# A change to a kernel

A Trainium2 kernel in raw Bass. Each change is traced through the code before it is run; then its result is given, and at the end why.

## The inputs

From the reference program:

~~~python
D_MODEL = 1024
BATCH = 1
SEQ = 256
DEPTH = 1
DEC_BATCH = 8
DEC_SEQ = 8
PAST_LEN = 1024
PAGE_SIZE = 128
HEAD_DIM = 64
N_HEADS = D_MODEL // HEAD_DIM
A_HEADS = N_HEADS // 2
B_HEADS = N_HEADS - A_HEADS
B_KV_HEADS = 2
B_GROUP = B_HEADS // B_KV_HEADS
A_PATTERNS = ((128, 1), (512, 4), (2048, 16))
A_BUF_MAX = 2048
CMP_LEN = 32
CMP_STRIDE = 16
CMP_HID = 256
SEL_BLOCK = 64
SEL_TOPN = 16
WIN = 512
BAND_BLOCK = 128
SEL_QBLOCK = 16
ROPE_THETA = 500000.0
ROT_DIM = HEAD_DIM // 4
ATTN_SCALE = HEAD_DIM ** -0.5
PEER_HEADS = 8
PEER_KEYS = 128
PEER_EXPERTS = PEER_KEYS * PEER_KEYS
PEER_DK = 256
PEER_TOPK = 16
PEER_CHUNK = 256
LN_EPS = 1e-5
DN_ALPHA = (2 * DEPTH) ** 0.25
DN_BETA = (8 * DEPTH) ** -0.25
PROJ_SIZES = (A_HEADS * HEAD_DIM,) * 3 + (B_HEADS * HEAD_DIM,) + (B_KV_HEADS * HEAD_DIM,) * 6 + (3 * B_HEADS,)
PROJ_DIM = sum(PROJ_SIZES)
kernel_name = 'hymba_longnet_nsa_peer'
~~~

The reference program's inputs, by name, type and shape:

~~~text
x_prompt: float32 [1, 256, 1024]
x_sample: float32 [8, 8, 1024]
cache_a_k: float32 [1, 8, 1024, 8, 64]
cache_a_v: float32 [1, 8, 1024, 8, 64]
cache_cmp_k: float32 [1, 80, 128, 2, 64]
cache_cmp_v: float32 [1, 80, 128, 2, 64]
cache_sel_k: float32 [1, 80, 128, 2, 64]
cache_sel_v: float32 [1, 80, 128, 2, 64]
cache_win_k: float32 [1, 8, 512, 2, 64]
cache_win_v: float32 [1, 8, 512, 2, 64]
page_table: int32 [8, 8]
w_in: float32 [1, 1024, 2840]
w_o: float32 [1, 1024, 1024]
cmp_pe_k: float32 [1, 32, 64]
cmp_w1_k: float32 [1, 2048, 256]
cmp_w2_k: float32 [1, 256, 64]
cmp_pe_v: float32 [1, 32, 64]
cmp_w1_v: float32 [1, 2048, 256]
cmp_w2_v: float32 [1, 256, 64]
ln1_g: float32 [1, 1024]
ln1_b: float32 [1, 1024]
ln2_g: float32 [1, 1024]
ln2_b: float32 [1, 1024]
peer_wq: float32 [1, 1024, 2048]
peer_k1: float32 [1, 8, 128, 128]
peer_k2: float32 [1, 8, 128, 128]
peer_u: float32 [1, 16384, 1024]
peer_v: float32 [1, 16384, 1024]
~~~

## The kernel

This version passes the check below. Parts that the changes do not touch are left out, as marked.

~~~python
from contextlib import ExitStack
import numpy as np
import concourse.bass as bass
from concourse import mybir
F32 = mybir.dt.float32
F32R = mybir.dt.float32r
BF16 = mybir.dt.bfloat16
I32 = mybir.dt.int32
U32 = mybir.dt.uint32
ALU = mybir.AluOpType
ACT = mybir.ActivationFunctionType
AX = mybir.AxisListType
class Names:
    pass
P = 128
D = 1024
# ... lines 17 to 19 left out
NT = 8
ROWS = SEQ + NB * NT
TILES = 3
RT = [P, P, NB * NT]
# ... lines 24 to 30 left out
ROT = HD // 4
HALF = ROT // 2
# ... lines 33 to 49 left out
BIG_LOW = 2 * KVH * 16 * HD
# ... lines 51 to 54 left out
def project_block(nc, d, t, s):
    with ExitStack() as ctx:
# ... lines 57 to 61 left out
        low = t.big[0:64, BIG_LOW:BIG_LOW + 512]
# ... lines 63 to 81 left out
        def _(sp):
# ... lines 83 to 100 left out
            for i in range(TILES):
                sp.dma_start(d.o_kv[P * i:P * i + RT[i], :], hk[0:RT[i], i, 512:1024]).then_inc(s["out_kv"], 16)
# ... lines 103 to 112 left out
            for i in range(TILES):
                sp.dma_start(d.o_av[P * i:P * i + RT[i], :], hk[0:RT[i], i, 0:512]).then_inc(s["out0"], 16)
            sp.wait_ge(s["gate"], 2)
            sp.dma_start(d.gate_rows, t.gates[0:RT[2], 2, :]).then_inc(s["out0"], 16)
            sp.wait_ge(s["out0"], 16 * 10)
        @block.tensor
        def _(pe):
            def turn(i):
                pe.wait_ge(s["c0"], 32)
                pe.wait_ge(s["roped"], i + 1)
                for g in range(5):
                    u = 5 * i + g
                    if u >= 2:
                        pe.wait_ge(s["turned_out"], u - 1)
                    for c in range(4 if g < 4 else 2):
                        mm = pe.transpose(pt[u % 2][:, c, 0:RT[i]], hr[i][0:RT[i], (4 * g + c) * P:(4 * g + c + 1) * P],
                                          ident[0:RT[i], 0:RT[i]])
                    mm.then_inc(s["turned"], 1)
                    if 8 <= u < 12:
                        turn_prompt((u - 8) // KVH, u % KVH)
# ... lines 133 to 155 left out
        def _(act):
            def evac(n):
                if n:
                    act.wait_ge(s["evac"], 3 * n)
                for i in range(TILES):
# ... lines 161 to 164 left out
                    if i == 2:
                        c = WCOLS[n]
                        act.activation(low[:, 0:c], ps[3 * (n % 2) + 2][64:P, 0:c], ACT.Copy).then_inc(s["h_low"], 1)
# ... lines 168 to 172 left out
            for u, (n, x) in enumerate(steps):
# ... lines 174 to 181 left out
                act.activation(wh[:, u % 2, 0:c], w[u % 3][:, 0:c], ACT.Copy).then_inc(s["w_hi"], 1)
# ... lines 183 to 190 left out
            act.activation(t.gates[:, 0:2, :], hk[:, 0:2, HK_GL:HK_W], ACT.Exp, scale=-1.0).then_inc(s["gate_e"], 1)
            act.activation(t.gates[0:RT[2], 2, :], hk[0:RT[2], 2, HK_GL:HK_W], ACT.Exp, scale=-1.0).then_inc(s["gate_e"], 1)
        @block.vector
        def _(ve):
            cos = lambda i: c0[:, P + HALF * i:P + HALF * (i + 1)]
            sin = lambda i: c0[:, P + HALF * (TILES + i):P + HALF * (TILES + i + 1)]
            def split(u):
# ... lines 198 to 206 left out
                ve.tensor_tensor(wl[:, u % 2, 0:c], w[u % 3][:, 0:c], wh[:, u % 2, 0:c].bitcast(F32), ALU.subtract).then_inc(s["w_lo"], 1)
            def turned_out(i):
                for g in range(5):
                    u, n = 5 * i + g, 4 if g < 4 else 2
                    ve.wait_ge(s["turned"], u + 1)
                    ve.tensor_copy(TT[:, 4 * g:4 * g + n, P * i:P * i + RT[i]], pt[u % 2][:, 0:n, 0:RT[i]]).then_inc(s["turned_out"], 1)
# ... lines 213 to 218 left out
            def turn_rope(i):
# ... lines 220 to 224 left out
                x1, x2 = z[:, :, 0:HALF], z[:, :, HALF:ROT]
# ... lines 226 to 233 left out
                ve.tensor_tensor(x1, rt[0:r, 0], rt[0:r, 1], ALU.subtract).then_inc(s["rope_c"], 1)
                ve.tensor_tensor(x2, rt[0:r, 2], rt[0:r, 3], ALU.add).then_inc(s["roped"], 1)
# ... lines 236 to 250 left out
            for a in g2:
                ve.tensor_scalar(a, a, 1.0, None, ALU.add).then_inc(s["gate_a"], 1)
# ... lines 253 to 283 left out
def load_cmp_pages(eng, t, d, s, slot, first, places=range(PAGES)):
    for p in places:
        r = eng.value_load(t.ptab[0:1, bass.ds(first + p, 1)], min_val=0, max_val=79)
        eng.dma_start(t.cpg[:, slot, p % PAGES].rearrange("p a k r g -> p (a k r g)"),
                      d.cmp_pool[bass.ds(r, 1)].rearrange("a p n -> p (a n)")).then_inc(s[f"cmp_pg{slot}"], 16)
def compress_block(nc, d, t, s):
    with ExitStack() as ctx:
        sb = lambda n, sh, dt=F32: ctx.enter_context(nc.sbuf_tensor(n, sh, dt))
        hid = sb("cmp_hidden", [P, 2, 2, KVH, NC_ALL])
        bias = sb("cmp_bias", [P, 2, 2])
# ... lines 294 to 350 left out
        def _(act):
            for u, (b, a) in enumerate(units):
# ... lines 353 to 358 left out
                for h in range(2):
                    act.activation(hid[:, u % 2, h, :, 0:n], ph[u % 2][:, h, :, 1:1 + n], ACT.Gelu_apprx_tanh,
                                   bias=bias[:, a, h:h + 1]).then_inc(s["cmp_gelu"], 1)
        @block.vector
        def _(ve):
            for u, (b, a) in enumerate(units):
                ve.wait_ge(s["cmp_hid"], u + 1)
                ve.sem_inc(s["cmp_slot_free"], 1)
                if b == 0:
                    ve.tensor_copy(bias[:, a, :], ph[u % 2][:, :, 0, 1 + PE_BLOCK]).then_inc(s["cmp_bias"], 1)
# ... lines 369 to 398 left out
NSEL = 17
def attention_block(nc, d, t, s, front):
    with ExitStack() as ctx:
# ... lines 402 to 429 left out
        x1 = wk[0:64, 512:512 + NB * NSEL]
# ... lines 431 to 438 left out
        bank = lambda i: t.psum[:, i]
        KINDS = ["A", "cmp", "sel", "win"]
        units = [(i, c, k) for i in range(2) for c in range(4) for k in KINDS]
        NU = len(units)
# ... lines 443 to 450 left out
        def _(sp):
            for b in range(NB):
# ... lines 453 to 459 left out
                for p in range(PAGES):
                    r = sp.value_load(t.ptab[0:1, b * PAGES + p:b * PAGES + p + 1], min_val=0, max_val=79)
                    sp.dma_start(pg[:, q, p].rearrange("p a n -> p (a n)"),
                                 d.sel_pool[bass.ds(r, 1)].rearrange("a p n -> p (a n)")).then_inc(s[f"ld_pg{q}"], 16)
# ... lines 464 to 476 left out
        def _(gp):
            for done in front.values():
                gp.sem_clear(done)
# ... lines 480 to 494 left out
        def _(pe):
# ... lines 496 to 549 left out
            pe.matmul(bank(7)[0:64, 0:NB * NSEL], ca[0:64, CA_GS:CA_GS + 64], x1[:], start=True, stop=True).then_inc(s["i_mm"], 1)
# ... lines 551 to 577 left out
            def turn(b, n):
                w = 4 * b + n
                pe.wait_ge(s["s_exp"], 3 * b + (1 if n < 2 else 3))
                if w >= 2:
                    pe.wait_ge(s["s_turned_out"], w - 1)
                o = bank(3 + w % 2)
                a, z = sA[:, b % 2, :], sB[:, b % 2, :]
                id64 = ident[0:64, 0:64]
                if n < 2:
                    for j in range(4):
                        mm = pe.transpose(o[:, j * P:(j + 1) * P], a[:, 4 * n + j:PAST:8], ident)
                elif n == 2:
                    for j in range(8):
                        mm = pe.transpose(o[:, j * 64:(j + 1) * 64], z[:, SS + j * P:SS + (j + 1) * P], id64)
                else:
                    for j in range(4):
                        pe.transpose(o[:, j * 64:(j + 1) * 64], z[:, SW + j:SW + 512:4], id64)
                    pe.transpose(o[0:NT, 256:320], z[:, SS + PAST:SS + NKA], id64)
                    pe.transpose(o[0:NT, 320:384], z[:, SW + 512:SW + NKW], id64)
                    mm = pe.transpose(o[0:NT, 384:512], a[:, PAST:NKA], ident)
                mm.then_inc(s["s_turned"], 1)
            def values(b):
# ... lines 600 to 638 left out
        def _(act):
# ... lines 640 to 646 left out
            def p_out(u):
# ... lines 648 to 653 left out
                act.activation(dst, src, ACT.Copy).then_inc(s["p_turned_out"], 1)
            def p_OT(u):
                i, c, k = units[u]
                act.wait_ge(s["p_pv"], u + 1)
                act.activation(OT[:, c + (0 if k == "A" else 4), P * i:P * i + P], bank(6 + (k != "A"))[:, 0:P], ACT.Copy).then_inc(s["p_OT"], 1)
# ... lines 659 to 668 left out
            act.activation(pcT[:].rearrange("p b r -> p (b r)"), bank(1)[0:NC_S, :], ACT.Copy).then_inc(s["i_pc"], 1)
            def s_exp(b, n):
# ... lines 671 to 677 left out
                act.activation(v, v, ACT.Exp, bias=z[:, 0:1], accum_out=z[:, 1:2]).then_inc(s["s_exp"], 1)
# ... lines 679 to 717 left out
        def _(ve):
# ... lines 719 to 752 left out
            def p_weigh(u):
# ... lines 754 to 761 left out
                if k != "A":
# ... lines 763 to 765 left out
                    ve.tensor_tensor(z, z, gate, ALU.mult).then_inc(s["p_fac"], 1)
# ... lines 767 to 780 left out
            ve.wait_ge(s["p_pv"], NU)
            over = lambda z: z.unsqueeze(2).broadcast_to([64, NB, NC_S])
            ve.wait_ge(s["i_mm"], 1)
            ve.tensor_scalar(pc[:].rearrange("p b n -> p (b n)"), bank(0)[0:64, 0:NB * NC_S], SCALE, None, ALU.mult).then_inc(s["i_dve"], 1)
# ... lines 785 to 787 left out
            ve.tensor_tensor(pc[:], pc[:], over(cst[:, 0]), ALU.add).then_inc(s["i_pc"], 1)
            ve.wait_ge(s["i_pc"], 3)
            ve.tensor_reduce(cst[:, 1], pc[:], AX.X, ALU.add).then_inc(s["i_dve"], 1)
# ... lines 791 to 793 left out
            ve.tensor_tensor(pc[:], pc[:], over(cst[:, 1]), ALU.mult).then_inc(s["i_pc"], 1)
            ve.wait_ge(s["i_mm"], 3)
            ve.tensor_copy(x1[:], bank(2)[0:64, 0:NB * NSEL]).then_inc(s["i_pc"], 1)
            ve.wait_ge(s["i_mm"], 4)
            ve.tensor_scalar(imp[:], bank(7)[0:64, 0:NB * NSEL].rearrange("p (b j) -> p b j", j=NSEL)[:, :, 14:0:-1], -1.0, None, ALU.mult).then_inc(s["i_sel"], 1)
# ... lines 799 to 810 left out
            ve.tensor_scalar(pen[:, :, 1:15], pen[:, :, 1:15], NEG, None, ALU.mult).then_inc(s["i_pen"], 1)
# ... lines 812 to 821 left out
            def normed(b):
# ... lines 823 to 827 left out
                ve.tensor_tensor(stB[:, b, :, 3], stB[:, b, :, 2], gs[:, b, 1:3], ALU.mult).then_inc(s["s_fac"], 1)
# ... lines 829 to 833 left out
                ve.tensor_scalar(z, o[0:64, P:2 * P], gs[:, b, 0:1], None, ALU.mult).then_inc(s["s_branch"], 1)
                ve.tensor_scalar(oA[:, q, :], o[:, 0:P], stA[:, b, 2:3], None, ALU.mult)
                ve.wait_ge(s["s_branch"], 2 * b + 1)
                ve.scalar_tensor_tensor(z, o[0:64, 2 * P:3 * P], stB[:, b, 0, 3:4], z, ALU.mult, ALU.add).then_inc(s["s_branch"], 1)
                ve.wait_ge(s["s_branch"], 2 * b + 2)
                ve.scalar_tensor_tensor(z, o[0:64, 3 * P:4 * P], stB[:, b, 1, 3:4], z, ALU.mult, ALU.add).then_inc(s["s_normed"], 1)
            for b in range(NB):
# ... lines 841 to 847 left out
                for x in range(2):
                    ve.wait_ge(s["s_scores"], chunk(b, 1 + x) + 1)
                    c = slice(512 * x, 512 * (x + 1))
# ... lines 851 to 857 left out
                for x in range(2):
                    ve.wait_ge(s["s_scores"], chunk(b, 4 + x) + 1)
                    m = pen[:, b, 8 * x:8 * x + 8].unsqueeze(2).broadcast_to([64, 8, 64])
                    read(ve.scalar_tensor_tensor(z[:, SS + 512 * x:SS + 512 * (x + 1)].rearrange("p (j n) -> p j n", n=64),
                                                 bank(chunk(b, 4 + x) % 3)[0:64].rearrange("p (j n) -> p j n", n=64), SCALE, m, ALU.mult, ALU.add))
# ... lines 863 to 865 left out
NH = 8
HH = 2 * NH
TOPK = 16
PAIRS = [TOPK // (a + 1) for a in range(8)]
POFF = [sum(PAIRS[:a]) for a in range(9)]
# ... lines 871 to 881 stand in the diff
            ve.scalar_tensor_tensor(y[:, c], x[:, c], ALPHA, self.psum(i, h), ALU.mult, ALU.add).then_inc(s["ln_sum"], 1)
        for h in range(2):
            ve.wait_ge(s["ln_sum"], 2 * T + h + 1)
            if h == 0 and T:
                ve.wait_ge(s["ln_mean"], T)
            ve.bn_stats(bn[0:r, 6 * h:6 * h + 6], y[:, 512 * h:512 * (h + 1)]).then_inc(s["ln_st"], 1)
        ve.wait_ge(s["ln_st"], 2 * T + 2)
        ve.bn_aggr(mv[0:r, i, 0:2], bn[0:r, :]).then_inc(s["ln_mean"], 1)
# ... lines 890 to 918 stand in the diff
        pe.wait_ge(s["hp_out"], n - 1)
    for k in range(KD):
        mm = pe.matmul(t.psum[:, 5 + 2 * m, 0:SEQ], u[:, k * P:(k + 1) * P], t.xT[:, k, 0:SEQ], start=(k == 0), stop=(k == KD - 1))
    mm.then_inc(s["hp_mm"], 1)
def early_out(act, d, t, s, n, m, stored=None):
# ... lines 924 to 926 left out
    act.activation(t.hp[:, m], t.psum[:, 5 + 2 * m, 0:SEQ], ACT.Copy).then_inc(s["hp_out"], 1)
    act.wait_ge(s["hp_out"], n + 1)
    act.dma_start(d.early[bass.ds(n, 1)].rearrange("a p r -> p (a r)"), t.hp[:, m]).then_inc(s[f"st_h{m}"], 16)
def route_block(nc, d, t, s):
    with ExitStack() as ctx:
        sb = lambda n, sh, dt=F32: ctx.enter_context(nc.sbuf_tensor(n, sh, dt))
        wo = t.big[:].rearrange("p (k n) -> p k n", k=KD)
        xr = sb("x_rows", [P, TILES, D])
        ln = sb("ln1", [P, 2, D])
# ... lines 936 to 958 left out
        ii = sb("ids_int", [P, 2, SEQ], I32)
        ui = sb("row_ids_int", [P, 64], I32)
        bn = sb("ln1_bn", [P, 12])
        mv = sb("ln1_mv", [P, TILES, 4])
        io = sb("iota_pairs", [P, NPAIR])
# ... lines 964 to 970 stand in the diff
        after_unit = {4: 0, 5: 1, 6: 2}
        def load_early(sp, n):
            sp.dma_start(t.big[:, n % 4 * D:(n % 4 + 1) * D], d.peer_u[4 * n]).then_inc(s[f"ld_p{n % 4}"], 16)
        @block.sync
        def _(sp):
            for i in range(TILES):
                sp.dma_start(xr[0:RT[i], i, :], d.x_rows[P * i:P * i + RT[i], :]).then_inc(s["ld_xr"], 16)
            sp.dma_start(ln[:, 0, :], d.ln1_g.partition_broadcast(P)).then_inc(s["ld_xr"], 16)
            sp.dma_start(ln[:, 1, :], d.ln1_b.partition_broadcast(P)).then_inc(s["ld_xr"], 16)
            sp.dma_start(io[:], d.iota_pairs).then_inc(s["ld_ky"], 16)
            sp.dma_start(ky[:], d.peer_keys).then_inc(s["ld_ky"], 16)
            for j in range(HH):
                if j >= 4:
                    sp.wait_ge(s["q_mm"], j - 3)
                if j == 8:
                    sp.wait_ge(s["o_mm"], TILES)
# ... lines 987 to 989 left out
            sp.wait_ge(s["ln_l"], TILES)
            sp.wait_ge(s["ln_r"], TILES)
            sp.dma_start(t.x1[64:P, 2, :], t.x1[0:64, 2, :]).then_inc(s["x1_twice"], 16)
            sp.dma_start(t.big[:, BIG_IOTA:BIG_IOTA + P], d.iota).then_inc(s["iota_in"], 16)
            sp.dma_start(t.big[:, 4 * D:5 * D], d.ln2_g.partition_broadcast(P)).then_inc(s["ld_ln2"], 16)
            sp.dma_start(t.big[:, 5 * D:6 * D], d.ln2_b.partition_broadcast(P)).then_inc(s["ld_ln2"], 16)
            for n in range(4, EARLY_R):
# ... lines 997 to 999 left out
        def _(pe):
            def early(n):
                pe.wait_ge(s[f"ld_p{n % 4}"], 16 * (n // 4 + 1))
                early_hidden(pe, t, s, n, n % 2, t.big[:, n % 4 * D:(n % 4 + 1) * D])
            for i in range(TILES):
                r = slice(P * i, P * i + RT[i])
                for h in range(2):
                    for k in range(KD):
                        if i == 0 and h == 0 and k % 4 == 0:
                            pe.wait_ge(s[f"ld_wo{k // 4}"], 32)
                        mm = pe.matmul(bank(2 * i + h)[0:RT[i], :], OT[:, k, r], wo[:, k, 512 * h:512 * (h + 1)],
                                       start=(k == 0), stop=(k == KD - 1))
                mm.then_inc(s["o_mm"], 1)
            for x in range(2 * TILES):
                i = x // 2
                pe.wait_ge(s["ln_r" if x % 2 else "ln_l"], i + 1)
                if x >= 2:
                    pe.wait_ge(s["x_out"], x - 1)
                for y in range(4):
                    k = 4 * (x % 2) + y
                    mm = pe.transpose(bank(6 + x % 2)[:, y * P:y * P + RT[i]], x1[0:RT[i], i, k * P:(k + 1) * P], ident[0:RT[i], 0:RT[i]])
# ... lines 1021 to 1023 left out
            for g in range(4):
# ... lines 1025 to 1032 left out
                for i, l in by_group[g]:
# ... lines 1034 to 1036 left out
                    for j in range(4):
                        for r0, q in ([(0, 4 * l + j)] if i < 2 else [(0, 4 * l + j), (64, 4 * l + 8 + j)]):
                            mm = pe.matmul(bank(2 + u % 2)[r0:r0 + RT[i], j * P:(j + 1) * P], qT[:, q, P * i:P * i + RT[i]], ky[:, q, :],
# ... lines 1040 to 1043 left out
            for n in range(len(after_unit), EARLY_R):
                early(n)
            pe.wait_ge(s["hp_out"], EARLY_R)
            pe.wait_ge(s["id_sum"], len(units))
            pe.wait_ge(s["g_fin"], 1)
            for i in range(2):
                h = slice(8 * i, 8 * i + 8)
# ... lines 1051 to 1054 left out
        def _(act):
            for i in range(TILES):
                norm.root(act, i)
                norm.scale(act, i)
            for x in range(2 * TILES):
                i, c = x // 2, 4 * (x % 2)
                act.wait_ge(s["x_turn"], x + 1)
                act.activation(xT[:, c:c + 4, P * i:P * i + RT[i]], bank(6 + x % 2).rearrange("p (c q) -> p c q", q=P)[:, :, 0:RT[i]],
                               ACT.Copy).then_inc(s["x_out"], 1)
            act.wait_ge(s["x_out"], 6)
            for g in range(4):
                for j in range(4 * g, 4 * g + 4):
                    act.wait_ge(s["q_mm"], j + 1)
                    act.activation(qT[:, j, :], bank(j % 2)[:, 0:ROWS], ACT.Copy).then_inc(s["q_out"], 1)
                for x in by_group[g]:
                    u = units.index(x)
# ... lines 1071 to 1073 left out
                    act.activation(sc[:, u % 3], bank(2 + u % 2).rearrange("p (j n) -> p j n", n=P), ACT.Copy).then_inc(s["sc_out"], 1)
                    if u in after_unit:
                        early_out(act, d, t, s, after_unit[u], after_unit[u] % 2)
                if g == 0:
                    act.activation(t.x1h[:], xT[:, :, 0:SEQ], ACT.Copy).then_inc(s["x_hi"], 1)
            for n in range(len(after_unit), EARLY_R):
                early_out(act, d, t, s, n, n % 2)
            act.wait_ge(s["g_sub"], 1)
            act.activation(bv[:], bv[:], ACT.Exp).then_inc(s["g_exp"], 1)
        @block.gpsimd
# ... lines 1084 to 1090 stand in the diff
                y = v[:, q].rearrange("p (h e) k -> p h e k", e=2)
                gp.wait_ge(s["top2"], 4 * (u + 1))
                if u:
                    gp.wait_ge(s["bei"], 2 * u)
                for a in range(8):
                    n, o = PAIRS[a], POFF[a]
                    gp.tensor_tensor(cv[:, :, o:o + n], y[:, :, 1, 0:n], y[:, :, 0, a].unsqueeze(2).broadcast_to([P, 2, n]), ALU.add)
                gp.tensor_tensor(cv[:, :, POFF[8]:NPAIR], y[:, :, 0, 8:16], y[:, :, 1, 0].unsqueeze(2).broadcast_to([P, 2, 8]), ALU.add)\
# ... lines 1099 to 1103 left out
                gp.tensor_scalar(i128[:, q], z[:, :, 0, :], float(P), None, ALU.mult).then_inc(s["pr128"], 1)
                gp.wait_ge(s["pr128"], u + 1)
                for a in range(8):
                    n, o = PAIRS[a], POFF[a]
                    gp.tensor_tensor(ci[:, q, :, o:o + n], z[:, :, 1, 0:n], i128[:, q, :, a].unsqueeze(2).broadcast_to([P, 2, n]), ALU.add)
                gp.tensor_tensor(ci[:, q, :, POFF[8]:NPAIR], i128[:, q, :, 8:16], z[:, :, 1, 0].unsqueeze(2).broadcast_to([P, 2, 8]), ALU.add)\
# ... lines 1110 to 1114 left out
                gp.tensor_tensor(pi[:, q].rearrange("p h k n -> p h n k"), eq[:, q], ci[:, q].unsqueeze(3).broadcast_to([P, 2, NPAIR, TOPK]), ALU.mult).then_inc(s["id_mul"], 1)
                if u == 0:
                    gp.wait_ge(s["x_hi"], 1)
                    gp.tensor_tensor(t.x1l[:], xT[:, :, 0:SEQ], t.x1h[:].bitcast(F32), ALU.subtract).then_inc(s["x_lo"], 1)
        @block.vector
        def _(ve):
            ve.wait_ge(s["ld_ky"], 32)
            ve.tensor_copy(iop[:], io[:].unsqueeze(2).broadcast_to([P, NPAIR, TOPK])).then_inc(s["g_den"], 1)
            ve.wait_ge(s["g_den"], 1)
            ve.wait_ge(s["ld_xr"], 80)
            for i in range(TILES):
# ... lines 1126 to 1133 stand in the diff
                    ve.max(vals(j)[:, 0:8], src(j)).then_inc(s[a], 1)
                ve.wait_ge(s[a], base + n)
                for j in range(n):
                    ve.max_index(idxs(j)[:, 0:8], vals(j)[:, 0:8], src(j))
                    ve.match_replace(src2(j), vals(j)[:, 0:8], src(j), LOW).then_inc(s[b], 1)
                ve.wait_ge(s[b], base + n)
# ... lines 1140 to 1144 left out
            def ids_of(u):
                ve.wait_ge(s["id_mul"], u + 1)
                ve.tensor_reduce(ids[:, head(u):head(u) + 2], pi[:, u % 2], AX.X, ALU.add).then_inc(s["id_sum"], 1)
# ... lines 1148 to 1173 left out
            ve.tensor_tensor(bv[:], bv[:], over(den[:, 1]), ALU.subtract).then_inc(s["g_sub"], 1)
            ve.wait_ge(s["g_exp"], 1)
            ve.tensor_reduce(den[:, 0], bv[:], AX.X, ALU.add).then_inc(s["g_den"], 1)
# ... lines 1177 to 1179 left out
            ve.tensor_tensor(bv[:], bv[:], over(den[:, 0]), ALU.mult).then_inc(s["g_fin"], 1)
# ... lines 1181 to 1204 left out
NE = 128
GT = 8
GRP = 64
HWC = TILES * P
assert ROWS + RT[2] == HWC
BIG_HG = 6 * D
BIG_IOTA = BIG_HG + 4 * SEQ
UN = 4
UP = 8
NS = NB * NT
def expert_block(nc, d, t, s):
    with ExitStack() as ctx:
        sb = lambda n, sh, dt=F32: ctx.enter_context(nc.sbuf_tensor(n, sh, dt))
        W = sb("gate_matrix", [P, 2, NE, GRP])
        Wt = sb("gate_tile", [P, 2, P])
        us = t.big[:, 0:2 * D].rearrange("p (s n) -> p s n", s=2)
        vs = t.big[:, 2 * D:4 * D].rearrange("p (s n) -> p s n", s=2)
        ln = t.big[:, 4 * D:6 * D].rearrange("p (s n) -> p s n", s=2)
        uh, ul = sb("u_hi", [P, 2, D], F32R), sb("u_lo", [P, 2, D], F32R)
        with ExitStack() as only:
            A = only.enter_context(nc.sbuf_tensor("gated_i1", [P, 2, GT, P], F32))
            up = only.enter_context(nc.sbuf_tensor("early_u", [P, 2, D], F32))
        vh, vl = sb("v_hi", [P, 2, D], F32R), sb("v_lo", [P, 2, D], F32R)
# ... lines 1228 to 1230 left out
        E = t.OT[:].rearrange("p k n -> p (k n)")[:, 0:2 * GT * NE].rearrange("p (s r j) -> p s r j", s=2, r=GT)
        iof = t.big[:, BIG_IOTA:BIG_IOTA + P]
        gr = sb("gathered", [P, 4, D])
        junk = sb("products", [P, D], BF16)
        none = junk[:, 0:512]
        h4 = sb("sample_h4", [P, UN])
        hs = sb("sample_h", [P, 64])
        half_sums = t.OT[:].rearrange("p k n -> p (k n)")
        acc, low = half_sums[:, 0:D], half_sums[0:64, D:2 * D]
        bn = sb("ln2_bn", [P, 12])
        mv = sb("ln2_mv", [P, TILES, 4])
        block = ctx.enter_context(nc.Block())
        bank = lambda i: t.psum[:, i]
        slot = lambda q: t.psum[:, 2 * q:2 * q + 2].rearrange("p b n -> p (b n)")
# ... lines 1245 to 1255 stand in the diff
        def _(sp):
            def load_u(n, p, m):
                sp.wait_ge(s["u_lo"], n - 1)
                sp.dma_start(us[:, m], d.peer_u[bass.ds(p, 1)].rearrange("a p n -> p (a n)")).then_inc(s[f"ld_u{m}"], 16)
            def load_v(p, m):
                sp.wait_ge(s["v_lo"], p - 1)
                sp.dma_start(vs[:, m], d.peer_v[bass.ds(p, 1)].rearrange("a p n -> p (a n)")).then_inc(s[f"ld_v2{m}"], 16)
            def load_w(p, m):
                sp.wait_ge(s["hw"], p + 1)
                sp.dma_start(Wt[:, m], d.gate_w[bass.ds(p, 1)].rearrange("a p r -> p (a r)")).then_inc(s[f"ld_w{m}"], 16)
            def load_h(e, m):
                sp.dma_start(t.hp[:, m], d.early[bass.ds(e, 1)].rearrange("a p r -> p (a r)")).then_inc(s[f"ld_h{m}"], 16)
# ... lines 1268 to 1271 left out
            for g in range(2):
                sp.wait_ge(s["W_out"], STEPS * (g + 1) + 2)
                for x in range(4):
                    n = slice(32 * x, 32 * (x + 1))
# ... lines 1276 to 1285 left out
            def body(i, k, left):
                p = i * UP + k
                if left > 2:
                    load_w(p + 2, k % 2)
                    load_v(p + 2, k % 2)
                n = i * 6 + plain(k)
                if k % 4 == 0 and left > 8:
                    sp.wait_ge(s["hw"], p + 3)
                    load_h(i * 2 + (k // 4 + 2), k // 4)
                elif k % 4 and left > 4 + (k % 4 == 3):
                    load_u(n + 4, p + (5 if k % 4 < 3 else 6), plain(k) % 2)
            with sp.Fori(0, POS - 1) as i:
                for k in range(UP):
# ... lines 1299 to 1308 stand in the diff
        def _(pe):
            pe.sem_inc(s["c_mm"], 2)
            pe.sem_inc(s["y_mm"], 1)
            def product1(n, q):
                pe.wait_ge(s["u_lo"], n + 1)
                pe.wait_ge(s["gelu"], n)
                for k in range(KD):
                    kc = slice(k * P, (k + 1) * P)
                    pe.matmul(H[:, 0:SEQ], uh[:, q, kc], x1h[:, k, :], start=(k == 0), stop=False)
                    pe.matmul(H[:, 0:SEQ], uh[:, q, kc], x1l[:, k, :], start=False, stop=False)
                    mm = pe.matmul(H[:, 0:SEQ], ul[:, q, kc], x1h[:, k, :], start=False, stop=(k == KD - 1))
                mm.then_inc(s["h_mm"], 1)
            def product2(p, q, stop):
                pe.wait_ge(s["hw_lo"], p + 3)
                pe.wait_ge(s["v_lo"], p + 1)
                for i in range(2):
                    r = slice(i * P, (i + 1) * P)
                    for x, (a, b) in enumerate(((hwh, vh), (hwh, vl), (hwl, vh))):
                        for h in range(2):
                            mm = pe.matmul(bank(2 * i + h), a[:, q, r], b[:, q, 512 * h:512 * (h + 1)], start=False,
                                           stop=stop and x == 2, skip_group_check=True)
                    if stop:
                        mm.then_inc(s["y_done"], 1)
                if not stop:
                    mm.then_inc(s["y_mm"], 1)
            def gate_rows(c, q):
# ... lines 1335 to 1337 left out
                for r in range(GT):
                    mm = pe.matmul(out[:, r * NE:(r + 1) * NE], A[:, q, r, :], E[:, q, r, :], start=True, stop=True)
                mm.then_inc(s["c_mm"], 1)
            for g in range(GROUPS):
                with pe.Fori(0, STEPS // 4) as i:
                    for x in range(2):
                        for q in range(2):
                            gate_rows(i * 4 + (STEPS * g + 2 * x + q), q)
                        pe.wait_ge(s[f"ld_e{x}"], i * 16 + (32 * g + 16))
                        early_hidden(pe, t, s, i * 2 + (EARLY_R + 4 * g + x), x, up[:, x])
                if g == 1:
                    pe.wait_ge(s["u_lo"], 1)
                    for k in range(KD):
                        kc = slice(k * P, (k + 1) * P)
                        pe.matmul(H[:, 0:SEQ], uh[:, 0, kc], x1h[:, k, :], start=(k == 0), stop=False)
                        pe.matmul(H[:, 0:SEQ], uh[:, 0, kc], x1l[:, k, :], start=False, stop=False)
                        mm = pe.matmul(H[:, 0:SEQ], ul[:, 0, kc], x1h[:, k, :], start=False, stop=(k == KD - 1))
                    mm.then_inc(s["h_mm"], 1)
            product1(1, 1)
            pe.wait_ge(s["zero"], 1)
            pe.wait_ge(s["W_out"], GROUPS * STEPS + 2)
# ... lines 1359 to 1370 stand in the diff
                    product1(NU - 6 + plain(k) + 2, plain(k) % 2)
        @block.scalar
        def _(act):
            act.sem_inc(s["W_out"], 2)
            def u_hi(q, w):
                act.wait_ge(s[f"ld_u{q}"], w)
                act.activation(uh[:, q], us[:, q], ACT.Copy).then_inc(s["u_hi"], 1)
            def v_hi(p, q):
                act.wait_ge(s[f"ld_v2{q}"], (p - q) * 8 + 16)
                act.wait_ge(s["y_mm"], p + 1)
                act.activation(vh[:, q], vs[:, q], ACT.Copy).then_inc(s["v_hi"], 1)
            def W_out(c, g, r, q):
                act.wait_ge(s["c_mm"], c + 3)
                act.activation(W[:, g % 2, :, bass.ds(r, GT)], slot(q).rearrange("p (r j) -> p j r", j=NE), ACT.Copy)\
# ... lines 1385 to 1388 left out
            def hidden_early(e, m):
                act.wait_ge(s[f"ld_h{m}"], (e - m) * 8 + 16)
                act.activation(t.hp[:, m], t.hp[:, m], ACT.Gelu_apprx_tanh).then_inc(s["gelu_p"], 1)
            for g in range(GROUPS):
                if g >= 2:
                    act.wait_ge(s[f"st_w{g - 2}"], 64)
                with act.Fori(0, STEPS // 4) as i:
                    for x in range(2):
                        for q in range(2):
                            W_out(i * 4 + (STEPS * g + 2 * x + q), g, i * (4 * GT) + (2 * x + q) * GT, q)
                        early_out(act, d, t, s, i * 2 + (EARLY_R + 4 * g + x), x, i * 16 + (8 * EARLY_R + 32 * g))
# ... lines 1400 to 1404 left out
            hidden_early(0, 0)
            def body(i, p, k, n, half, left=NE):
                q = k % 2
                v_hi(p, q)
                act.wait_ge(s["hw"], p + 3)
                act.activation(hwh[:, q, :], hw[:, q, :], ACT.Copy).then_inc(s["hw_hi"], 1)
                m = plain(k) % 2
# ... lines 1412 to 1438 stand in the diff
            def onehots(c, q):
                ve.wait_ge(s["c_mm"], c + 1)
                ve.tensor_tensor(E[:, q], iof.unsqueeze(1).broadcast_to([P, GT, NE]),
                                 t.i2[:, bass.ds(c * GT, GT)].unsqueeze(2).broadcast_to([P, GT, NE]), ALU.is_equal)
                for r in range(GT):
# ... lines 1444 to 1459 stand in the diff
            def add_value(m, x):
                ve.wait_ge(s[f"ld_g{x}"], (m - x) * 4 + 16 * 17)
                ve.wait_ge(s["values"], m + 1)
                ve.scalar_tensor_tensor(acc, gr[:, x], hs[:, bass.ds(m, 1)], acc, ALU.mult, ALU.add).then_inc(s["values"], 1)
            def body(i, p, k, n, half, left=NE):
                q, m = k % 2, plain(k) % 2
                if k % 4:
# ... lines 1467 to 1473 stand in the diff
                ve.tensor_tensor(hw[:, q, 0:P], src[:, 0:P], Wt[:, q], ALU.mult)
                ve.tensor_tensor(hw[:, q, P:SEQ].rearrange("p (g r) -> p g r", g=2), src[:, P:SEQ].rearrange("p (g r) -> p g r", g=2),
                                 W[:, :, bass.ds(p, 1), :].rearrange("p g a r -> p g (a r)"), ALU.mult).then_inc(s["hw"], 1)
                v_lo(p, q)
                ve.wait_ge(s["hw_hi"], p + 1)
                ve.tensor_tensor(hwl[:, q], hw[:, q], hwh[:, q].bitcast(F32), ALU.subtract).then_inc(s["hw_lo"], 1)
# ... lines 1480 to 1492 stand in the diff
            for half in range(2):
                if half:
# ... lines 1495 to 1523 stand in the diff
                gp.indirect_dma_start(gr[:, m % UN, :], None, d.peer_u_rows, bass.IndirectOffsetOnAxis(t.uix[:, m:m + 1], 0))\
                  .then_inc(s[f"ld_g{m % UN}"], 16)
            def gather_v(m):
                gp.indirect_dma_start(gr[:, m % UN, :], None, d.peer_v.rearrange("a p n -> (a p) n"), bass.IndirectOffsetOnAxis(t.vix[:, m:m + 1], 0))\
                  .then_inc(s[f"ld_g{m % UN}"], 16)
            for m in range(UN):
                gather_u(m)
            for n in range(EARLY_R, EARLY):
# ... lines 1532 to 1538 stand in the diff
                if m < UN:
                    gp.wait_ge(s["dots"], 60 + m + 1)
                else:
# ... lines 1542 to 1549 stand in the diff
    inv = np.power(np.float32(500000.0), -np.arange(HALF, dtype=np.float32) / np.float32(HALF)).astype(np.float32)
    for i in range(TILES):
        pos = (np.arange(P) + P * i) if i < 2 else PAST + np.arange(P) % NT
        ang = pos.astype(np.float32)[:, None] * inv[None, :]
        c0[:, P + HALF * i:P + HALF * (i + 1)] = np.cos(ang)
        c0[:, P + HALF * (TILES + i):P + HALF * (TILES + i + 1)] = np.sin(ang)
# ... lines 1556 to 1578 left out
def layouts(x):
    a = {n: np.asarray(v) for n, v in x.items()}
    out = constants()
    rows = np.concatenate([a["x_prompt"].reshape(SEQ, D), a["x_sample"].reshape(NB * NT, D)])
# ... lines 1583 to 1588 left out
    qb = qb.reshape(D, HEADS, HD)[:, pair].reshape(D, 512)
# ... lines 1590 to 1630 left out
def build(nc, d, upto=9):
    with ExitStack() as ctx:
# ... lines 1633 to 1635 left out
        t.psum = ctx.enter_context(nc.psum_tensor("psum", [P, 8, 512], F32))
# ... lines 1637 to 1663 left out
        t.x1 = sb("x1", [P, TILES, D])
# ... lines 1665 to 1705 left out
~~~

## The check

Each version is built for the chip and then run in the instruction-level simulator with its race detector on. The run must end, and the outputs must be finite and agree with the reference within bounds. A version can fail by a data race, a semaphore race, a deadlock, NaN or inf, wrong values, a read of memory that it has not written, or a refusal by the build. The simulator fills memory that was never written with NaN and refuses most reads of bytes that still belong to an earlier tile.

## Change 1, to the kernel above

~~~diff
--- before.py
+++ after.py
@@ -871,11 +871,14 @@
 NPAIR = POFF[8] + 8
 HU = 2 * NH + NH // 2
 LOW = -3e38
+LEFT = 640
 class Norm:
-    def __init__(self, s, first, x, psum, y, lnp, bn, mv):
-        self.s, self.first, self.x, self.psum, self.y, self.lnp, self.bn, self.mv = s, first, x, psum, y, lnp, bn, mv
+    def __init__(self, s, first, order, x, psum, y, lnp, bn, mv):
+        self.s, self.first, self.order, self.x, self.psum, self.y, self.lnp, self.bn, self.mv = s, first, order, x, psum, y, lnp, bn, mv
+    def turn(self, i):
+        return self.first + self.order.index(i)
     def moments(self, ve, i):
-        s, T, r = self.s, self.first + i, RT[i]
+        s, T, r = self.s, self.turn(i), RT[i]
         x, y, bn, mv = self.x(i), self.y(i), self.bn, self.mv
         for h in range(2):
             c = slice(512 * h, 512 * (h + 1))
@@ -890,29 +893,35 @@
         ve.wait_ge(s["ln_mean"], T + 1)
         ve.tensor_scalar(mv[0:r, i, 2:3], mv[0:r, i, 1:2], EPS, None, ALU.add).then_inc(s["ln_var"], 1)
     def root(self, act, i):
-        act.wait_ge(self.s["ln_var"], self.first + i + 1)
+        act.wait_ge(self.s["ln_var"], self.turn(i) + 1)
         z = self.mv[0:RT[i], i, 2:3]
         act.activation(z, z, ACT.Sqrt).then_inc(self.s["ln_root"], 1)
+    def centre(self, ve, i):
+        s, c = self.s, slice(0, LEFT)
+        y = self.y(i)[:, c]
+        ve.scalar_tensor_tensor(y, y, self.mv[0:RT[i], i, 0:1], self.lnp[0:RT[i], 0, c], ALU.subtract, ALU.mult).then_inc(s["ln_lg"], 1)
     def factors(self, ve, i):
-        s, T, mv = self.s, self.first + i, self.mv[0:RT[i], i, :]
+        s, T, mv = self.s, self.turn(i), self.mv[0:RT[i], i, :]
         ve.wait_ge(s["ln_root"], T + 1)
         ve.reciprocal(mv[:, 2:3], mv[:, 2:3]).then_inc(s["ln_fac"], 1)
         ve.wait_ge(s["ln_fac"], 2 * T + 1)
         ve.scalar_tensor_tensor(mv[:, 3:4], mv[:, 0:1], -1.0, mv[:, 2:3], ALU.mult, ALU.mult).then_inc(s["ln_fac"], 1)
+    def left(self, ve, i):
+        s, T, c = self.s, self.turn(i), slice(0, LEFT)
+        y = self.y(i)[:, c]
+        ve.wait_ge(s["ln_lg"], T + 1)
+        ve.scalar_tensor_tensor(y, y, self.mv[0:RT[i], i, 2:3], self.lnp[0:RT[i], 1, c], ALU.mult, ALU.add).then_inc(s["ln_l"], 1)
     def scale(self, act, i):
-        act.wait_ge(self.s["ln_fac"], 2 * (self.first + i + 1))
-        mv = self.mv[0:RT[i], i, :]
-        act.activation(self.y(i), self.y(i), ACT.Identity, scale=mv[:, 2:3], bias=mv[:, 3:4]).then_inc(self.s["ln_scaled"], 1)
-    def gain(self, eng, i, h):
-        s, T, r, c = self.s, self.first + i, RT[i], slice(512 * h, 512 * (h + 1))
-        mid, end = [("ln_lg", "ln_l"), ("ln_rg", "ln_r")][h]
+        act.wait_ge(self.s["ln_fac"], 2 * (self.turn(i) + 1))
+        mv, y = self.mv[0:RT[i], i, :], self.y(i)[:, LEFT:D]
+        act.activation(y, y, ACT.Identity, scale=mv[:, 2:3], bias=mv[:, 3:4]).then_inc(self.s["ln_scaled"], 1)
+    def right(self, gp, i):
+        s, T, r, c = self.s, self.turn(i), RT[i], slice(LEFT, D)
         y = self.y(i)[:, c]
-        eng.wait_ge(s["ln_scaled"], T + 1)
-        if T and h:
-            eng.wait_ge(s[end], T)
-        eng.tensor_tensor(y, y, self.lnp[0:r, 0, c], ALU.mult).then_inc(s[mid], 1)
-        eng.wait_ge(s[mid], T + 1)
-        eng.tensor_tensor(y, y, self.lnp[0:r, 1, c], ALU.add).then_inc(s[end], 1)
+        gp.wait_ge(s["ln_scaled"], T + 1)
+        gp.tensor_tensor(y, y, self.lnp[0:r, 0, c], ALU.mult).then_inc(s["ln_rg"], 1)
+        gp.wait_ge(s["ln_rg"], T + 1)
+        gp.tensor_tensor(y, y, self.lnp[0:r, 1, c], ALU.add).then_inc(s["ln_r"], 1)
 EARLY, EARLY_R = 32, 16
 def early_hidden(pe, t, s, n, m, u):
     if not isinstance(n, int) or n >= 2:
@@ -964,7 +973,7 @@
         block = ctx.enter_context(nc.Block())
         OT, x1, ident = t.OT, t.x1, t.c0[:, 0:P]
         bank = lambda i: t.psum[:, i]
-        norm = Norm(s, 0, lambda i: xr[0:RT[i], i, :], lambda i, h: bank(2 * i + h)[0:RT[i], :], lambda i: x1[0:RT[i], i, :], ln, bn, mv)
+        norm = Norm(s, 0, [0, 1, 2], lambda i: xr[0:RT[i], i, :], lambda i, h: bank(2 * i + h)[0:RT[i], :], lambda i: x1[0:RT[i], i, :], ln, bn, mv)
         by_group = [[(0, 0), (1, 0)], [(0, 1), (1, 1)], [(0, 2), (1, 2), (2, 0)], [(0, 3), (1, 3), (2, 1)]]
         units = [x for g in by_group for x in g]
         head = lambda u: 8 * units[u][0] + 2 * units[u][1]
@@ -1084,7 +1093,7 @@
         def _(gp):
             gp.wait_ge(s["ld_xr"], 80)
             for i in range(TILES):
-                norm.gain(gp, i, 1)
+                norm.right(gp, i)
             gp.wait_ge(s["ln_r"], TILES)
             for u in range(len(units)):
                 q = u % 2
@@ -1126,8 +1135,9 @@
                 r = RT[i]
                 ve.wait_ge(s["o_mm"], i + 1)
                 norm.moments(ve, i)
+                norm.centre(ve, i)
                 norm.factors(ve, i)
-                norm.gain(ve, i, 0)
+                norm.left(ve, i)
             def top16(n, base, src, src2, vals, idxs, names):
                 a, b, c = names
                 for j in range(n):
@@ -1245,11 +1255,12 @@
         H = bank(6)
         x1 = lambda i: t.x1[0:RT[i], i, :]
         sums = lambda i, h: bank(2 * i + h) if i < 2 else low[:, 512 * h:512 * (h + 1)]
-        norm = Norm(s, TILES, x1, sums, x1, ln, bn, mv)
+        norm = Norm(s, TILES, [2, 0, 1], x1, sums, x1, ln, bn, mv)
         x1h, x1l = t.x1h, t.x1l
         GROUPS, STEPS = SEQ // GRP, GRP // GT
         NU = NE - EARLY
         POS = NE // UP
+        DOTS0, FIRST = 8, 7
         def plain(k):
             return 3 * (k // 4) + k % 4 - 1
         @block.sync
@@ -1299,10 +1310,10 @@
                     body(i, k, NE)
             for k in range(UP):
                 body(POS - 1, k, UP - k)
-            for i in range(TILES):
+            for i in norm.order:
                 for h, done in enumerate(("ln_l", "ln_r")):
-                    c = slice(512 * h, 512 * (h + 1))
-                    sp.wait_ge(s[done], TILES + i + 1)
+                    c = (slice(0, LEFT), slice(LEFT, D))[h]
+                    sp.wait_ge(s[done], norm.turn(i) + 1)
                     sp.dma_start(d.o_y[P * i:P * i + RT[i], c], x1(i)[:, c]).then_inc(s["st_y"], 16)
             sp.wait_ge(s["st_y"], 96)
         @block.tensor
@@ -1359,12 +1370,11 @@
             for i in range(4):
                 mm = pe.matmul(bank(i), none[:, 0:P], none, start=True, stop=False, skip_group_check=True)
             mm.then_inc(s["y_mm"], 1)
-            for half in range(2):
-                with pe.Fori(0, POS // 2 - half) as i:
-                    for k in range(UP):
-                        product2(i * UP + (NE // 2 * half + k), k % 2, False)
-                        if k % 4:
-                            product1(i * 6 + (NU // 2 * half + plain(k) + 2), plain(k) % 2)
+            with pe.Fori(0, POS - 1) as i:
+                for k in range(UP):
+                    product2(i * UP + k, k % 2, False)
+                    if k % 4:
+                        product1(i * 6 + (plain(k) + 2), plain(k) % 2)
             for k in range(UP):
                 product2(NE - UP + k, k % 2, k == UP - 1)
                 if k % 4 and plain(k) + 2 < 6:
@@ -1412,27 +1422,30 @@
                 if k % 4 and left > 2 + (k % 4 > 1):
                     u_hi(m, (n - m) * 8 + 32)
                 if not half and k % 4 == UN - 1:
-                    act.wait_ge(s["dots"], p + 1)
-                    act.activation(hs[:, bass.ds(i * UP + (k - 3), UN)], h4[:], ACT.Copy).then_inc(s["dots_kept"], 1)
+                    act.wait_ge(s["dots"], p + (DOTS0 + 1))
+                    act.activation(hs[:, bass.ds(i * UP + (DOTS0 + k - 3), UN)], h4[:], ACT.Copy).then_inc(s["dots_kept"], 1)
                 if k % 4 and left > 1:
                     hidden(n + 1, 1 - m)
                 if k % 4 == 3 and left > 1:
-                    hidden_early(i * 2 + (POS * half + k // 4 + 1), 1 - k // 4)
+                    hidden_early(i * 2 + (2 * FIRST * half + k // 4 + 1), 1 - k // 4)
             for half in range(2):
                 if half:
-                    act.wait_ge(s["dots_kept"], 17)
+                    act.wait_ge(s["dots_kept"], 2 * FIRST + 1)
                     act.activation(hs[:], hs[:], ACT.Gelu_apprx_tanh).then_inc(s["n_gelu"], 1)
-                with act.Fori(0, POS // 2 - half) as i:
+                with act.Fori(0, POS - 1 - FIRST if half else FIRST) as i:
                     for k in range(UP):
-                        body(i, i * UP + (NE // 2 * half + k), k, i * 6 + (NU // 2 * half + plain(k)), half)
+                        body(i, i * UP + (UP * FIRST * half + k), k, i * 6 + (6 * FIRST * half + plain(k)), half)
             for k in range(UP):
-                body(POS // 2 - 1, NE - UP + k, k, NU - 6 + plain(k), 1, UP - k)
-            for i in range(TILES):
+                body(POS - 1 - FIRST, NE - UP + k, k, NU - 6 + plain(k), 1, UP - k)
+                if k == 3:
+                    norm.root(act, 2)
+                if k == 6:
+                    norm.scale(act, 2)
+            for i in range(2):
                 norm.root(act, i)
                 norm.scale(act, i)
         @block.vector
         def _(ve):
-            ve.memset(none, 0.0).then_inc(s["zero"], 1)
             ve.wait_ge(s["iota_in"], 16)
             ve.sem_inc(s["hw"], 2)
             ve.sem_inc(s["hw_lo"], 2)
@@ -1444,16 +1457,23 @@
                     one = bass.ds(c * GT + r, 1)
                     ins = ve.tensor_scalar(A[:, q, r], iof, t.i1[:, one], t.gt[:, one], ALU.is_equal, ALU.mult)
                 ins.then_inc(s["onehot"], 1)
+            def dot(m, x, out):
+                ve.tensor_tensor_reduce(junk[:], gr[:, x], t.x1[:, 2, :], 1.0, 0.0, ALU.mult, ALU.add, out).then_inc(s["dots"], 1)
             def u_lo(n, q):
                 ve.wait_ge(s["u_hi"], n + 1)
                 ve.tensor_tensor(ul[:, q], us[:, q], uh[:, q].bitcast(F32), ALU.subtract).then_inc(s["u_lo"], 1)
             def v_lo(p, q):
                 ve.wait_ge(s["v_hi"], p + 1)
                 ve.tensor_tensor(vl[:, q], vs[:, q], vh[:, q].bitcast(F32), ALU.subtract).then_inc(s["v_lo"], 1)
+            ve.wait_ge(s["x1_twice"], 16)
             for g in range(GROUPS):
-                with ve.Fori(0, STEPS // 2) as i:
-                    for q in range(2):
-                        onehots(i * 2 + (STEPS * g + q), q)
+                for x in range(2):
+                    with ve.Fori(0, STEPS // 4) as i:
+                        for q in range(2):
+                            onehots(i * 2 + (STEPS * g + STEPS // 2 * x + q), q)
+                    m = 2 * g + x
+                    ve.wait_ge(s[f"ld_g{m % 4}"], 16 * (m // 4 + 1))
+                    dot(m, m % 4, hs[:, m:m + 1])
                 if g == 1:
                     u_lo(0, 0)
                     u_lo(1, 1)
@@ -1467,7 +1487,7 @@
                     ve.wait_ge(s["gelu"], n + 1)
                     src = hg[:, m]
                 else:
-                    ve.wait_ge(s["gelu_p"], i * 2 + (POS * half + k // 4 + 1))
+                    ve.wait_ge(s["gelu_p"], i * 2 + (2 * FIRST * half + k // 4 + 1))
                     src = t.hp[:, k // 4]
                 ve.wait_ge(s["hw_lo"], p + 1)
                 ve.wait_ge(s[f"ld_w{q}"], (p - q) * 8 + 16)
@@ -1480,13 +1500,14 @@
                 if k % 4 and left > 2 + (k % 4 > 1):
                     u_lo(n + 2, m)
                 if not half:
-                    ve.wait_ge(s[f"ld_g{k % 4}"], (p - k % 4) * 4 + 16)
+                    ve.wait_ge(s[f"ld_g{k % 4}"], (p - k % 4) * 4 + (4 * DOTS0 + 16))
                     if k % 4 == 0:
                         ve.wait_ge(s["dots_kept"], i * 2 + k // 4)
-                    ve.tensor_tensor_reduce(junk[:], gr[:, k % 4], t.x1[:, 2, :], 1.0, 0.0, ALU.mult, ALU.add, h4[:, k % 4:k % 4 + 1]).then_inc(s["dots"], 1)
-                elif left > 1:
+                    dot(p + DOTS0, k % 4, h4[:, k % 4:k % 4 + 1])
+                elif left > UP:
                     add_value(i * UP + k, k % 4)
-            ve.wait_ge(s["x1_twice"], 16)
+            ve.wait_ge(s["dots"], DOTS0)
+            ve.memset(none, 0.0).then_inc(s["zero"], 1)
             ve.sem_inc(s["dots_kept"], 1)
             ve.wait_ge(s["W_out"], GROUPS * STEPS + 2)
             ve.wait_ge(s["y_mm"], 2)
@@ -1495,29 +1516,32 @@
                     ve.wait_ge(s["n_gelu"], 1)
                     ve.memset(acc, 0.0)
                     ve.tensor_tensor(hs[:], hs[:], t.sg[:], ALU.mult).then_inc(s["values"], 1)
-                with ve.Fori(0, POS // 2 - half) as i:
+                with ve.Fori(0, POS - 1 - FIRST if half else FIRST) as i:
                     for k in range(UP):
-                        body(i, i * UP + (NE // 2 * half + k), k, i * 6 + (NU // 2 * half + plain(k)), half)
+                        body(i, i * UP + (UP * FIRST * half + k), k, i * 6 + (6 * FIRST * half + plain(k)), half)
             for k in range(UP):
-                body(POS // 2 - 1, NE - UP + k, k, NU - 6 + plain(k), 1, UP - k)
-                if k == UP - 2:
-                    add_value(63, 3)
-            ve.wait_ge(s["values"], 65)
-            ve.tensor_copy(low, acc[64:P]).then_inc(s["y_low"], 1)
-            ve.wait_ge(s["y_low"], 1)
-            ve.tensor_tensor(low, low, acc[0:64], ALU.add).then_inc(s["y_low"], 1)
-            ve.wait_ge(s["ld_ln2"], 32)
+                body(POS - 1 - FIRST, NE - UP + k, k, NU - 6 + plain(k), 1, UP - k)
+                if k == 0:
+                    ve.wait_ge(s["values"], 65)
+                    ve.tensor_copy(low, acc[64:P]).then_inc(s["y_low"], 1)
+                if k == 1:
+                    ve.wait_ge(s["y_low"], 1)
+                    ve.tensor_tensor(low, low, acc[0:64], ALU.add).then_inc(s["y_low"], 1)
+                if k == 3:
+                    ve.wait_ge(s["y_low"], 2)
+                    norm.moments(ve, 2)
+                if k == 5:
+                    ve.wait_ge(s["ld_ln2"], 32)
+                    norm.centre(ve, 2)
+                if k == 6:
+                    norm.factors(ve, 2)
+                    norm.left(ve, 2)
             for i in range(2):
                 ve.wait_ge(s["y_done"], i + 1)
                 norm.moments(ve, i)
-            norm.factors(ve, 0)
-            ve.wait_ge(s["y_low"], 2)
-            norm.moments(ve, 2)
-            norm.factors(ve, 1)
-            norm.gain(ve, 0, 0)
-            norm.factors(ve, 2)
-            norm.gain(ve, 1, 0)
-            norm.gain(ve, 2, 0)
+                norm.centre(ve, i)
+                norm.factors(ve, i)
+                norm.left(ve, i)
         @block.gpsimd
         def _(gp):
             def gather_u(m):
@@ -1532,7 +1556,11 @@
                 if n >= EARLY_R + 2:
                     gp.wait_ge(s["hp_mm"], n - 1)
                 gp.dma_start(up[:, n % 2], d.peer_u[4 * n]).then_inc(s[f"ld_e{n % 2}"], 16)
-            for m in range(UN, 64):
+                if n >= EARLY_R + 6 and n % 2 == 0:
+                    m = UN + (n - EARLY_R - 6) // 2
+                    gp.wait_ge(s["dots"], m - UN + 1)
+                    gather_u(m)
+            for m in range(m + 1, 64):
                 gp.wait_ge(s["dots"], m - UN + 1)
                 gather_u(m)
             for m in range(64):
@@ -1542,8 +1570,9 @@
                     gp.wait_ge(s["values"], m - UN + 2)
                 gather_v(m)
             gp.wait_ge(s["kept"], 16 * KEEPS)
-            for i in range(TILES):
-                norm.gain(gp, i, 1)
+            gp.wait_ge(s["ld_ln2"], 32)
+            for i in norm.order:
+                norm.right(gp, i)
 def constants():
     c0 = np.zeros((P, C0_W), np.float32)
     c0[:, 0:P] = np.eye(P, dtype=np.float32)
~~~

### Trace

**Step 1. The diff, hunk by hunk.**
- `Norm`: an `order` list and `turn(i)`; the column split moves from 512 to `LEFT = 640`. `gain` becomes `centre` and `left` (DVE, columns 0:640) and `right` (GpSimd, 640:1024). `scale` covers 640:1024 only. The wait on `s[end]` goes.
- Route block: order [0,1,2]; GpSimd calls `right`; DVE calls `centre` before `factors`, then `left`.
- Expert block: order [2,0,1]; `DOTS0 = 8`, `FIRST = 7`.
- SP: output stores follow `norm.order` and the 640 split.
- PE: two loops of 8 and 7 trips become one of 15.
- ACT: `dots` and `hs` offsets by 8; loops of 7 and 8 trips; `root(2)` and `scale(2)` inside the tail.
- DVE: eight dots in the gate phase, written straight to `hs`; the `none` memset and the `x1_twice` wait move; the tail holds the `low` sums and the norm of tile 2.
- GpSimd: gathers 4 to 8 are interleaved with the early loads; a `ld_ln2` wait is added.

**Step 2. Is the norm still the same function, and ordered?** `centre` gives (y − mean)·gain, and `left` multiplies by mv[2:3] and adds the bias. Together that is the layer norm. `centre` reads the mean after `ve.wait_ge(s["ln_mean"], T + 1)`, inside `moments`. The y sums were awaited through `ln_sum`, and the bn_stats reads through `ln_st` 2T+2. `left` waits `ln_lg` T+1, and `factors` waits `ln_fac` 2T+1 after the reciprocal. ACT's `scale` waits `ln_fac` 2(T+1) and touches 640:1024, while `centre` and `left` touch 0:640, so the two engines write disjoint bytes. Operands of `scalar_tensor_tensor` all start at partition 0, with a [P,1] scalar; legal.

**Step 3. Does any reader still assume a split at 512?** In route, PE's odd x transposes columns 512:1024 after `ln_r` only, yet 512:640 now come from DVE through `ln_l`. For tile i, x = 2i comes first on the same queue and waits `ln_l` i+1, so PE already holds that ordering. Even x reads 0:512, all under `ln_l`. SP's copy waits `ln_l` and `ln_r` at TILES. The output stores use the new slices with the matching semaphore. Closed by the wait at x = 2i.

**Step 4. Removed wait on `s[end]`.** It held GpSimd's tile T until `ln_r` reached T. Does data need it? Tiles are different rows or tile slots of x1, and the gains are read only. Inside a tile the add follows `gp.wait_ge(s["ln_rg"], T + 1)`. For the count on `ln_r`: each Q7 core takes instructions in FIFO order, and an instruction completes when all eight cores have, as the Trainium skill's GPSIMD page describes; hence add T completes no later than add T+1. The counter order stands.

**Step 5. Counts with the new order.** Turns in the expert block are 3 for tile 2, 4 for tile 0, 5 for tile 1. DVE runs 2, 0, 1; ACT runs `root(2)`, `scale(2)`, then 0 and 1; GpSimd and SP follow `norm.order`. Tile 2 waits `ln_var` 4, `ln_root` 4, `ln_fac` 8, `ln_scaled` 4, all one above what route left. Six stores give 96.

**Step 6. Dots in the gate phase.** STEPS = 8, GROUPS = 4. onehots index is i*2 + 8g + 4x + q, so g=0 gives 0..3, then 4..7; the last is 28..31. m = 2g + x runs 0..7. `ld_g` waits are 16 for m<4 and 32 for 4..7. In the main loop p=0 waits 4·8+16 = 48, the third gather of slot 0; p=55 waits 52·4+48 = 256, the sixteenth. `add_value` starts at 16·17. All agree.

**Step 7. Could GpSimd and DVE lock each other?** dot(4) follows onehot c=19 and needs gather 4, issued at n=22. Reaching there needs `hp_mm` ≥ 21, so hidden 20, which on PE follows gate rows c=9; DVE has c=9 without dot(4). Gather 4 waits `dots` ≥ 1, from dot(0) after c=3. Gather 7 at n=28 needs hidden 26 (c≤21) and `dots` ≥ 4 (dot 3 after c=15); dot(7) comes after c=31. Gather 8 at n=30 needs hidden 28 (c≤25) and `dots` ≥ 5, dot(4) after c=19. No cycle. Afterwards m=8, so `range(m + 1, 64)` starts at 9. Slot reuse: gather m waits `dots` m−3, meaning dot m−4 has finished reading.

**Step 8. `junk`, `none`, `x1`.** Dots write `junk`, whose first 512 columns are the zero operand. The memset now follows `ve.wait_ge(s["dots"], DOTS0)`; PE waits `zero` 1; DVE waits `y_mm` 2 before the next dot overwrites. The upper half of t.x1[:, 2] is awaited by `x1_twice` ahead of the first dot. Closed.

**Step 9. `hs` and the loop offsets.** Dots 0..7 fill columns 0..7. ACT at p=3 waits 12 = 8+4 and writes columns 8..11; the last trip (i=6, k=7) writes 60..63. `dots_kept` ends at 1+14 = 15 = 2·FIRST+1. The h4 reuse at k=4 waits only for 1, which the initial increment meets. DVE also waits `hw_hi` p+1 before that dot, however, and ACT, a strict FIFO, issues it after the copy, so the copy is covered. In the second half, i=0..7 gives p = 56..119, n = 42..89, values m = 0..63, so `values` reaches 65. The tail passes i=8: hidden_early at k=3 gives 16+14+1 = 31, and `gelu_p` at k=0 waits 31 while the last loop trip made index 30. PE and SP also run 15 trips plus a tail.

**Step 10. The tail, for a deadlock.** DVE at k=0 waits `values` 65, already issued by itself. At k=3 `low` is awaited by `y_low` 2, then `moments(2)`. ACT blocks at k=3 in `root(2)` until DVE finishes body 3 and the moments; body 3 needs v_hi, hw_hi and u_hi of k=3, all issued earlier in ACT's body 3. DVE's `factors(2)` at k=6 waits `ln_root` 4 from k=3. ACT's `scale(2)` waits `ln_fac` 8, and DVE's body 6 needs only ACT's body 6. No dot reads x1 tile 2 any longer, so its in-place update is free. `ld_ln2` 32 precedes `centre(2)`. PSUM moments of tiles 0 and 1 keep their `y_done` waits.

**Step 11. Left out.** The `kept` DMAs are not printed; nothing rests on them here. No tile grows.

**Step 12. Weighing.** No fault was met. The riskiest new access is the zero operand sharing `junk` with the early dots, closed by the `dots` wait before the memset and the `y_mm` wait after; next is the gather interleave, which step 7 orders. The remaining doubt is how the detector treats the two GpSimd increments without the removed wait. The forecast is a pass.

Verdict before the run: it passes the check (chance of passing: 82 in 100).

### Result

The version passed the check. It also gave the right result on a Trainium2 chip.

## Why change 1 passed

A near version deadlocked:

~~~text
DeadlockException: Deadlock detected!
simulate(): machine quiescent with 7 timeline(s) still parked — deadlock:
  Core 0: PE waits for DVE, DVE waits for PL, PL waits for PE.
  The program has branches, so an instruction said to be still to come may never run.
  Core 0: PE is stuck at I-8138 (EventSemaphore, just before kernel.py:1350): onehot (Sem215) is 20 and must be >= 21. DVE I-10525 (TensorScalarPtr, kernel.py:1458) would add 1, but comes 22 instructions after I-10446, where DVE is stuck; 5 more instructions would add to it.
[cut]
~~~

From that version to this one:

~~~diff
--- before.py
+++ after.py
@@ -1557,5 +1557,9 @@
                     gp.wait_ge(s["hp_mm"], n - 1)
                 gp.dma_start(up[:, n % 2], d.peer_u[4 * n]).then_inc(s[f"ld_e{n % 2}"], 16)
-            for m in range(UN, 64):
+                if n >= EARLY_R + 6 and n % 2 == 0:
+                    m = UN + (n - EARLY_R - 6) // 2
+                    gp.wait_ge(s["dots"], m - UN + 1)
+                    gather_u(m)
+            for m in range(m + 1, 64):
                 gp.wait_ge(s["dots"], m - UN + 1)
                 gather_u(m)
~~~

The likeliest place to break is the gate phase, where each `dot` waits for a gather. `dot(4)` runs on DVE after onehot c=19 and waits for the second gather in slot 0, m=4, which Pool issues.

In the near version that gather came after the whole early-load loop. The load at n=28 waits `hp_mm` ≥ 27, so it needs hidden product 26, which PE issues after gate rows c=20 and 21. PE needs onehot 21 for c=20, and DVE, parked before `dot(4)`, cannot supply it. The message fits: `onehot (Sem215) is 20 and must be >= 21`, with PE waiting for DVE, DVE for PL and PL for PE. The part shown does not name the waits of DVE and PL; that DVE sits at the gather wait and Pool at n=28 is likely.

The added lines issue `gather_u(4)` at n=22, behind `hp_mm` ≥ 21, hidden product 20 and so c ≤ 9, plus `dots` ≥ 1 from c=3. Gathers 5 to 8 follow at n=24 to 30 and need products 22, 24, 26 and 28, hence c ≤ 13, 17, 21 and 25, with `dots` 2 to 5. Each dot comes later than its gather's needs. The rule, in-order queues with no wait cycle, comes from the code and the message.

The trace in hindsight. The forecast was right, decided by step 7: "No cycle." Its counts recheck: hidden 20 after c=9, hidden 26 after c=21, hidden 28 after c=25.

One slip: step 5 says `ln_fac` 8 is among waits "all one above what route left"; route leaves 6, so 8 is two above. The other three are one above 3, and the order still holds.

The result settles, for the simulator, step 12's doubt about the two GpSimd increments without the removed wait. Step 11 rightly left the unprinted `kept` DMAs aside.

To carry over. When a consumer moves earlier into a phase fed by another queue, find where in that queue its producer stands and trace each wait ahead of it back to the consumer's own engine.
